# A change to a kernel

A Trainium2 kernel in raw Bass. Each change is traced through the code before it is run; then its result is given, and at the end why.

## The inputs

From the reference program:

~~~python
D_MODEL = 2048
BATCH = 1
SEQ = 512
DEPTH = 1
HEAD_DIM = 64
N_HEADS_A = 16
N_HEADS_B = 16
N_KV_B = 2
REP_B = N_HEADS_B // N_KV_B
D_A = N_HEADS_A * HEAD_DIM
D_B = N_HEADS_B * HEAD_DIM
D_KV_B = N_KV_B * HEAD_DIM
D_MIX = D_A + D_B
IN_COLS = 3 * D_A + D_B + 2 * D_KV_B
N_ALIBI = N_HEADS_A + N_HEADS_B
DILATED_CFG = ((128, 1), (512, 4), (2048, 16))
SWA_WINDOW = 128
BLK = 128
D_FF = -(-(8 * D_MODEL) // (3 * 256)) * 256
EPS = 1e-6
kernel_name = "hybrid_dilated_swa_sink_alibi"
_drawn_inputs = setup_inputs
def setup_inputs(seed: int = 0) -> dict:
    key = jax.random.key(seed)
    ks = jax.random.split(key, 12)
    f32 = jnp.float32
    x = jax.random.normal(ks[0], (BATCH, SEQ, D_MODEL), f32)
    attn_norm = 1.0 + 0.05 * jax.random.normal(ks[1], (DEPTH, D_MODEL), f32)
    w_in = jax.random.normal(ks[2], (DEPTH, D_MODEL, IN_COLS), f32) * D_MODEL ** -0.5
    sinks = 0.5 * jax.random.normal(ks[3], (DEPTH, N_HEADS_B), f32)
    out_norm_a = 1.0 + 0.05 * jax.random.normal(ks[4], (DEPTH, D_A), f32)
    out_norm_b = 1.0 + 0.05 * jax.random.normal(ks[5], (DEPTH, D_B), f32)
    w_out = jax.random.normal(ks[6], (DEPTH, D_MIX, D_MODEL), f32) * D_MIX ** -0.5
    ffn_norm = 1.0 + 0.05 * jax.random.normal(ks[7], (DEPTH, D_MODEL), f32)
    w_gate = jax.random.normal(ks[8], (DEPTH, D_MODEL, D_FF), f32) * D_MODEL ** -0.5
    w_up = jax.random.normal(ks[9], (DEPTH, D_MODEL, D_FF), f32) * D_MODEL ** -0.5
    w_down = jax.random.normal(ks[10], (DEPTH, D_FF, D_MODEL), f32) * D_FF ** -0.5
    final_norm = 1.0 + 0.05 * jax.random.normal(ks[11], (D_MODEL,), f32)
    return {"x": x, "attn_norm": attn_norm, "w_in": w_in, "sinks": sinks,
            "out_norm_a": out_norm_a, "out_norm_b": out_norm_b, "w_out": w_out,
            "ffn_norm": ffn_norm, "w_gate": w_gate, "w_up": w_up, "w_down": w_down,
            "final_norm": final_norm}
def setup_inputs(seed=0):
    import zlib
    import numpy as np
    out = dict(_drawn_inputs(seed))
    spreads = {}
    factors = {}
    for name, (base, spread) in spreads.items():
        noise = np.random.default_rng([zlib.crc32(name.encode()), seed]).standard_normal(out[name].shape)
        drawn = base * np.exp(spread * noise) if base else spread * noise
        out[name] = __import__('jax').numpy.asarray(drawn.astype(out[name].dtype))
    for name, factor in factors.items():
        out[name] = (out[name] * factor).astype(out[name].dtype)
    return out
~~~

## The kernel

This version passes the check below. Parts that the changes do not touch are left out, as marked.

~~~python
import numpy as np
import concourse.bass as bass
from concourse import mybir
from concourse.alu_op_type import AluOpType as ALU
ACT = mybir.ActivationFunctionType
AX_X = mybir.AxisListType.X
F32 = mybir.dt.float32
F32R = mybir.dt.float32r
BYTES = 4
P = 128
SEQ = 512
D = 2048
# ... lines 13 to 17 left out
FF = 5632
EPS = 1e-6
NT = SEQ // P
KD = D // P
NC = D // SEQ
# ... lines 23 to 35 left out
TILES = FF // P
DOUBLES = KD // 4
QUAD = 7
HALF = SEQ // 2
RING_T = 3
ALL_T = DOUBLES * TILES
# ... lines 42 to 46 left out
BANK_PT, BANK_O = 5, 7
# ... lines 48 to 57 left out
BANK_KB, BANK_VB = 2, 3
V1, V5, V6, V7, V3, V2, V4 = range(7)
V_UNITS = 28
V_BANK = ((0, 4), (5, 7), (2, 3), (0, 4), (2, 3), (5, 7), (0, 4))
BANK_Q0, BANK_K0, BANK_QB0, BANK_TURN = 1, 6, 1, 1
EARLY = tuple(("S", j) for j in range(4)) + sum(((("P", i), ("S", 4 + i)) for i in range(12)), ()) + tuple(("S", j) for j in range(16, 28))
WARM = 12
FIRST_SQ = NT
X_LOADED, X_SPILLED, X_BACK = 16, 32, 48
FAST = 7
P1, P5, P7, P6, P4, P2, P3 = range(FAST)
# ... lines 69 to 102 stand in the diff
SEVEN_BANK = (0, 4, 6, 1, 2, 3, 5)
WIDE_ORDER = ((("both", 0, QUAD), ("low", 0, QUAD)), (("low", 0, QUAD), ("both", 0, QUAD)),
              (("both", 0, QUAD), ("low", 0, QUAD)), (("low", 0, 4), ("both", 0, QUAD), ("low", 4, QUAD)))
POSTS = 5
BANK_R2 = 7
# ... lines 108 to 110 left out
E_A = {b: (e, k0) for b, _, _, k0, _, e in S_A}
E_B = {b: (e, k0) for b, _, _, k0, _, e in S_B}
# ... lines 113 to 115 left out
HEAD = [("A", 0, 0), ("A", 1, 3), ("B", 0, 6), ("B", 1, 8)]
def build(nc, x, x_turned, gain_cols, w_in, w_v, sinks, w_out, w_gu, w_down, final_norm, c_dist, c_lnm, c_band, c_slope, c_ident, x_mid, gu_mid, out):
    spot = [(nc.sbuf_base + 63) // 64 * 64]
    def sb(name, shape, dt=F32, at=None):
        place = spot[0] if at is None else at
        size = int(np.prod(shape[1:])) * BYTES
        t = nc.alloc_sbuf_tensor_at(name, shape, dt, offset=place)
        if at is None:
            spot[0] = place + (size + 31) // 32 * 32
        assert place + size <= nc.sbuf_usable_end, name
        ends[name] = place + size
        return t
# ... lines 128 to 148 left out
    place_x = spot[0]
# ... lines 150 to 220 left out
    place_d = place_s
    g_near = sb("g_near", [P, 4, 2, SEQ], at=place_d)
    g_far = [sb(f"g_far{i}", [P, 4, 2, SEQ], at=place_d + 16384 * (i + 1)) for i in range(2)]
    places_f = (place_w + 8192, place_w + 16384, place_s4 + 16384, place_s4 + 24576)
    f_hi = [sb(f"f_hi{r}", [P, 2, SEQ], F32R, at=at) for r, at in enumerate(places_f)]
    f_lo = [sb(f"f_lo{r}", [P, 2, SEQ], F32R, at=at + 4096) for r, at in enumerate(places_f)]
    places_a = [place_x + 24576 + 4096 * r for r in (2, 3, 0, 1)]
    a_hi = [sb(f"a_hi{r}", [P, 2, HALF], F32R, at=at) for r, at in enumerate(places_a)]
    a_lo = [sb(f"a_lo{r}", [P, 2, HALF], F32R, at=at + 2048) for r, at in enumerate(places_a)]
    place_u1 = place_s4 + 32768
    places_b = {("y", 0): (place_w, place_w + 4096), ("x", 0): (place_s4, place_s4 + 4096), ("z", 0): (place_s4 + 8192, place_s4 + 12288),
                ("y", 1): (place_u1, place_u1 + 4096), ("x", 1): (place_x + 12288, place_x + 16384), ("z", 1): (place_ez + 7168, place_x + 20480)}
    fast_raw = {(b, u): [sb(f"fast_{b}{u}{h}", [P, 2, SEQ], at=at) for h, at in enumerate(places)] for (b, u), places in places_b.items()}
    place_m = place_d + 49152
# ... lines 235 to 251 stand in the diff
    raw_loaded = [sem(f"raw_loaded{i}") for i in range(RING)]
    w_hi_done, w_lo_done, w_used = sem("w_hi_done"), sem("w_lo_done"), sem("w_used")
    x_loaded = [sem(f"x_loaded{i}") for i in range(len(X_PARTS))]
    row_loaded = [sem(f"row_loaded{t}") for t in range(NT)]
    x_moved = [sem(f"x_moved{n}") for n in range(NC)]
# ... lines 257 to 277 left out
    ssq_ready, ssq_summed, act_hi_done, act_lo_done = sem("ssq_ready"), sem("ssq_summed"), sem("act_hi_done"), sem("act_lo_done")
    grp_ready, grp_taken, y_done = sem("grp_ready"), sem("grp_taken"), sem("y_done")
    gs_done, silu_done, act_done = sem("gs_done"), sem("silu_done"), sem("act_done")
    s_raw_done, s_sum_done, s_hi_done, s_lo_done = sem("s_raw_done"), sem("s_sum_done"), sem("s_hi_done"), sem("s_lo_done")
    t_loaded = [sem(f"t_loaded{r}") for r in range(RING_T)]
    t_sum_done, t_hi_done, t_lo_done, t_used = sem("t_sum_done"), sem("t_hi_done"), sem("t_lo_done"), sem("t_used")
    prod_ready, bank_taken, folded, post_done = sem("prod_ready"), sem("bank_taken"), sem("folded"), sem("post_done")
    gu_stored = sem("gu_stored")
# ... lines 286 to 290 left out
    fast_loaded = {(b, u): at[2 * u:2 * u + 2] for b, at in (("x", raw_vx), ("y", [sem(f"fast_y_loaded{i}") for i in range(4)]), ("z", raw_vz)) for u in range(2)}
    f_sum_done, f_hi_done, f_lo_done, f_used = sem("f_sum_done"), sem("f_hi_done"), sem("f_lo_done"), sem("f_used")
    a_sum_done, a_hi_done, a_lo_done = sem("a_sum_done"), sem("a_hi_done"), sem("a_lo_done")
    kept, seeded, joined = sem("kept"), sem("seeded"), sem("joined")
    last_ready, gained, added, scaled_act = sem("last_ready"), sem("gained"), sem("added"), sem("scaled_act")
    w_out2 = w_out[0]
    w_down2 = w_down[0]
    x2, out2 = x[0], out[0]
    G_ATTN, G_FFN, G_OUT = 0, KD, 2 * KD
# ... lines 300 to 333 left out
    def x_part(k):
        return next(i for i, (k0, k1) in enumerate(X_PARTS) if k0 <= k < k1)
    def mix_bank(n, q):
        return bank[BANK_SET[n % 2][q]]
    def out_bank(g, n, t):
        return bank[BANK_SET[g * (n % 2)][t]]
    def mix_act(k):
        return (act_hi[:, k, :], act_lo[:, k, :]) if k < 4 else (act2_hi[:, k - 4, :], act2_lo[:, k - 4, :])
    def a_source(c, p, u):
        near, far = g_near[:, 2 * u:2 * u + 2, 0, :], g_far[c % 2][:, 2 * u:2 * u + 2, 0, :]
        if p == P1:
            return near[:, :, 0:HALF]
        if p == P4:
            return far[:, :, HALF:SEQ]
        if p == P2:
            return far[:, :, 0:HALF]
        return g_far[c % 2][:, 2 * u + (p == P7), 1, :].rearrange("p (k c) -> p k c", c=HALF)
# ... lines 351 to 382 stand in the diff
    def two_later(c, p):
        return (c, p + 2) if p + 2 < FAST else (c + 1, p + 2 - FAST)
    def with_bank(blocks, i):
        return max(j for j, b in enumerate(blocks) if b[1] == blocks[i][1]) + 1
# ... lines 387 to 395 left out
    def taken_by(i, gj):
        g = LOOP_G * i + gj
        return 4 * (g + 1) if isinstance(g, int) and g < 2 else 14 * g - 6
# ... lines 399 to 402 left out
        for i, at in ((0, 0), (1, 7 * HALF)):
            yield (four[:, at:at + SEQ], w_gu[bass.ds(g, 1), d, i, :, :].rearrange("o p c -> (o p) c"))
    @block.sync
    def _(sp):
        def load(u4, s, src, first=False):
# ... lines 408 to 460 left out
        for unit in range(15, 21):
# ... lines 462 to 464 left out
        for unit in range(21, 25):
# ... lines 466 to 469 left out
        for unit in range(25, 27):
            load_unit_in(unit)
        for unit in range(27, U_OUT):
# ... lines 473 to 480 left out
        def load_double(i, j):
# ... lines 482 to 484 left out
            sp.wait_ge(t_lo_done, 24 * i + j - 2)
            for dst, src in loads:
                sp.dma_start(dst, src).then_inc(t_loaded[r], 16)
        sp.wait_ge(w_lo_done, U_DOWN)
        for dst, src in double_loads(2, 0, 2):
            sp.dma_start(dst, src).then_inc(t_loaded[2], 16)
# ... lines 491 to 494 left out
                load_double(i, j)
        def load_gu(c, k):
            sp.dma_start(gu_tile(c, k).rearrange("p a c -> p (a c)"), gu_mid[tile_of(c, k), :, :]).then_inc(gu_loaded[k], 16)
        def load_block(b, c, u, h, far, right):
# ... lines 499 to 508 stand in the diff
            sp.dma_start(fast_raw[b, u][h][:, :, :],
                         w_down2[row:row + 256, 512 * n:512 * (n + 1)].rearrange("(k p) c -> p k c", p=P)).then_inc(fast_loaded[b, u][h], 16)
        def load_residual(t):
            sp.dma_start(x_res[t][:, :], x_mid[P * t:P * (t + 1), :]).then_inc(x_moved[t], 16)
# ... lines 513 to 551 stand in the diff
                sp.wait_ge(f_lo_done, v + 1)
                load_block("x", c, u, h, 1, 0)
            if p == P4:
                sp.wait_ge(f_lo_done, v + 1)
                if c < ENDING:
                    load_block("y", c + 1, u, h, 0, 0)
                else:
                    load_rest("y", u, h)
            if p == P3:
                sp.wait_ge(f_lo_done, v + 1)
                if c < ENDING:
                    load_block("z", c + 1, u, h, 1, 1)
                else:
                    load_rest("z", u, h)
            if p == P2:
                sp.wait_ge(f_lo_done, v + 1)
                if c < ENDING:
                    load_block("x", c + 1, u, h, 0, 1)
                elif h == 1:
                    load_residual(2 + u)
            if p == P1:
# ... lines 573 to 580 stand in the diff
                if c < ENDING:
                    for k in (2 * u, 2 * u + 1):
                        load_gu(c + 1, k)
            if (c, p, u, h) == (ENDING, P6, 1, 1):
                sp.wait_ge(a_lo_done, ITEM[c, P1, 1] + 1)
                for n in range(NC):
# ... lines 587 to 592 left out
        for n in range(2):
            cols = slice(512 * n, 512 * (n + 1))
# ... lines 595 to 598 left out
    def _(pe):
        def three(out_ap, st_hi, st_lo, mv_hi, mv_lo, start, stop):
            nc.tensor.matmul(out_ap, st_hi, mv_hi, start=start, stop=False, skip_group_check=True)
            nc.tensor.matmul(out_ap, st_lo, mv_hi, start=False, stop=False, skip_group_check=True)
            return nc.tensor.matmul(out_ap, st_hi, mv_lo, start=False, stop=stop, skip_group_check=True)
        def turn_mix(n):
            pe.wait_ge(grp_taken, 4 * (G_MIX + n) + 4)
            for q in range(NT):
                b = mix_bank(n, q)
                for t in range(NT):
                    mm = nc.tensor.transpose(b[:, P * t:P * (t + 1)], x_mix[n][:, t, P * q:P * (q + 1)], ident[:, :])
                mm.then_inc(xt_ready, 1)
        def spread_r(wide, count, b):
            pe.wait_ge(wide_done, count)
            for t in range(NT):
                mm = nc.tensor.transpose(bank[b][:, P * t:P * (t + 1)], wide[:, t, :], ident[:, :])
            mm.then_inc(rbc_ready, 1)
        def tall_unit(u4, j, b, hh, hl):
            pe.wait_ge(w_lo_done, 4 * u4 + j + 1)
            for k in range(4):
                ws = slice(P * k, P * (k + 1))
                mm = three(bank[b][:, :], w_hi[:, j, ws], w_lo[:, j, ws], hh[:, 4 * j + k, :], hl[:, 4 * j + k, :],
# ... lines 621 to 676 left out
        def mix_unit(n, k):
# ... lines 678 to 681 left out
            for t in range(NT):
# ... lines 683 to 686 left out
                mm = wide_products(t, mix_bank(n, t), ah, al, k, k % 4, k == 0, k == 7)
# ... lines 688 to 690 left out
        def double(j):
            r, (gj, d) = j % RING_T, place_of(0, j)
            pe.wait_ge(t_lo_done, j + 1)
            for banks in ((BOTH, OTHER), (CROSS, SPREAD)) if (gj, d) == (1, 0) else (range(NT),):
                if (gj, d) == (1, 0):
                    pe.wait_ge(s_raw_done, 35 if banks[0] == BOTH else 40)
                for q in range(2):
                    sh, sl = s_hi[2 * d + q], s_lo[2 * d + q]
                    for ti, si, which, h in PRODUCTS:
# ... lines 700 to 702 left out
                        mm = three(b, t_hi[r][:, ti, q, :], t_lo[r][:, ti, q, :], sh[:, si, :], sl[:, si, :],
                                   d == 0 and q == 0 and h == 0, d == DOUBLES - 1 and q == 1)
            mm.then_inc(t_used, 1)
        def double_wide(j):
            r, (g, d) = j % RING_T, (j // DOUBLES, j % DOUBLES)
            pe.wait_ge(t_lo_done, j + 1)
            for kind, i0, i1 in WIDE_ORDER[d]:
                for i in range(i0, i1):
                    ti, si, _ = SEVEN[i]
                    b = bank[SEVEN_BANK[i]]
                    if d == 0 and kind == "both" and g == 2:
                        pe.wait_ge(bank_taken, 4 if i < 4 else i + 1)
                    elif d == 0 and kind == "both":
                        pe.wait_ge(bank_taken, taken_by(0, g - 2) + 2 * (i + 1))
                    for q in range(2):
                        both = s_two[2 * d + q][:, si, :, :].rearrange("p a c -> p (a c)")
                        if kind == "both":
                            mm = nc.tensor.matmul(b[:, :], t_hi[r][:, ti, q, :], both, start=d == 0 and q == 0,
                                                  stop=d == DOUBLES - 1 and q == 1 and i < 4, skip_group_check=True)
                        else:
                            mm = nc.tensor.matmul(b[:, 0:HALF], t_lo[r][:, ti, q, :], both[:, 0:HALF], start=False,
                                                  stop=d == DOUBLES - 1 and q == 1 and i >= 4, skip_group_check=True)
# ... lines 725 to 748 stand in the diff
            pe.wait_ge(a_lo_done, ITEM[c, p, u] + 1)
# ... lines 750 to 756 stand in the diff
            for tp in range(2):
                for i in range(2):
                    ah, al = a_hi[ra][:, i, P * tp:P * (tp + 1)], a_lo[ra][:, i, P * tp:P * (tp + 1)]
                    mm = three(bank_of(c, p, h, tp)[:, :], ah, al, f_hi[rf][:, i, :], f_lo[rf][:, i, :],
                               (c, p, h) not in SEED and u == 0 and i == 0, u == 1 and i == 1)
            return mm
        def rest_unit(q, t, bank_used, first):
            u, ts = q % 2, slice(P * t, P * (t + 1))
            for i in range(2):
                mm = three(bank_used[:, :], r_hi[u][:, i, ts], r_lo[u][:, i, ts], last_hi[q][:, i, :], last_lo[q][:, i, :],
                           first and u == 0 and i == 0, u == 1 and i == 1)
            return mm
        def scores(a, h, blocks):
            kind, odd, _ = HEAD[h]
# ... lines 771 to 776 left out
        def turn_p(a, h, r):
            kind, _, r0 = HEAD[h]
# ... lines 779 to 783 left out
            for kb, qbs, c0 in (PT_A if kind == "A" else PT_B)[r]:
                for n, qb in enumerate(qbs):
                    e, k0 = where[qb]
                    e += P * kb - k0
                    mm = nc.tensor.transpose(bank[BANK_PT][:, c0 + P * n:c0 + P * (n + 1)],
# ... lines 789 to 904 left out
        for _ in range(WARM):
# ... lines 906 to 911 left out
        for g in range(2):
            for s in range(16):
# ... lines 914 to 916 left out
                if g == 1 and s == 2:
                    pe.wait_ge(sq_added, 2 * PAIRS)
                    pe.wait_ge(pt_lo_done, ROUNDS * PAIRS)
                    for kind, b in zip("AB", BANK_SQ):
                        for t in range(NT):
                            mm = nc.tensor.transpose(bank[b][:, P * t:P * (t + 1)], sq_sum[kind][:, P * t:P * (t + 1)], ident[:, :])
                        mm.then_inc(ssq_ready, 1)
# ... lines 924 to 929 left out
        for j in range(ALL_T):
# ... lines 931 to 935 left out
            else:
                double_wide(j)
            if j == 0:
                turn_mix(NC - 1)
# ... lines 940 to 950 stand in the diff
                for t in range(2):
                    mm = rest_unit(2 * i + u, t, last_bank(2 * i + t), False)
                    if u == 1:
                        mm.then_inc(last_ready, 1)
        for m in range(8, 16):
            t, n = LAST[m]
            pe.wait_ge(grp_taken, TAKEN_MIX + m - 7)
            for u in range(2):
                mm = rest_unit(2 * REST_COLS.index(n) + u, t, last_bank(m), True)
            mm.then_inc(last_ready, 1)
    @block.scalar
    def _(act):
        def split(u4, s, wait_slot=True):
# ... lines 964 to 966 left out
            nc.scalar.activation(w_hi[:, s, :], raw[:, s, :], ACT.Copy).then_inc(w_hi_done, 1)
        def x_high(k):
            act.wait_ge(x_loaded[x_part(k)], 16)
            nc.scalar.activation(h_hi[:, k, :], x_first[:, k, :], ACT.Copy,
                                 scale=gains[:, G_ATTN + k:G_ATTN + k + 1]).then_inc(xt_hi_done, 1)
# ... lines 972 to 1371 left out
        def six_groups(i):
            for j in range(8, 32):
# ... lines 1374 to 1376 left out
                elif j % 4 == 2:
# ... lines 1378 to 1381 left out
                if first and j == SPREAD_T + 3:
                    act.wait_ge(rbc_ready, 2)
                    nc.scalar.activation(r2_bc[:, :], bank[BANK_R2][:, :], ACT.Copy).then_inc(rbc_done, 1)
        six_groups(0)
        with act.Fori(1, 7) as i:
            six_groups(i)
# ... lines 1388 to 1407 stand in the diff
            elif p == P3:
                act.wait_ge(fast_loaded["z", u][h], loads_of("z", c, u, h, 1))
            else:
                act.wait_ge(fast_loaded["x", u][h], loads_of("x", c, u, h, 2))
            if v >= F_RING:
                act.wait_ge(f_used, v - F_RING + 1)
            nc.scalar.activation(flat(f_hi[v % F_RING]), flat(src), ACT.Copy).then_inc(f_hi_done, 1)
        def last_high(q):
            b, u, h = REST_RAW[q]
            act.wait_ge(fast_loaded[b, u][h], loads_of(b, CHUNKS, u, h, 1))
            act.wait_ge(f_used, len(UNITS) - F_RING + q // 2 + 1)
            nc.scalar.activation(flat(last_hi[q]), flat(fast_raw[b, u][h]), ACT.Copy).then_inc(f_hi_done, 1)
        def a_high(item):
            c, p, u = item
            i = ITEM[item]
            if p in SUMMED_A:
                act.wait_ge(a_sum_done, A_SUM[item])
            elif p == P1:
                act.wait_ge(act_done, GATE[c, 2 * u + 1])
# ... lines 1427 to 1474 stand in the diff
                    a_high(item)
            else:
                last_high(v + F_AHEAD - len(UNITS))
            for cd, p, h in finished_at(v - 1) if v > 0 else []:
                if cd < ENDING or p < P2:
                    keep(cd, p, h)
# ... lines 1481 to 1513 stand in the diff
            last_high(q)
        def squares_of(m0, count):
            for m in range(m0, m0 + count):
                t, n = LAST[m]
                act.wait_ge(grp_taken, TAKEN_MIX + m + 1)
                act.wait_ge(sq_done, FIRST_SQ + 16 + m)
                nc.scalar.activation(junk_last[:, :], x_res[t][:, 512 * n:512 * (n + 1)], ACT.Square,
# ... lines 1521 to 1523 left out
        act.wait_ge(gained, NC)
        nc.scalar.activation(x_res[NT - 1][:, D // 2:D], o_fin[:, 2:4, :].rearrange("p a c -> p (a c)"), ACT.Copy,
                             scale=inv[:, NT - 1:NT]).then_inc(scaled_act, 1)
        act.wait_ge(scaled_act, 1)
        act.dma_start(out2[P * (NT - 1):SEQ, D // 2:D], x_res[NT - 1][:, D // 2:D]).then_inc(stored, 16)
    @block.vector
    def _(dve):
        def split(u4, s):
            dve.wait_ge(w_hi_done, 4 * u4 + s + 1)
            nc.vector.tensor_tensor(w_lo[:, s, :], raw[:, s, :], w_hi[:, s, :].bitcast(F32), ALU.subtract).then_inc(w_lo_done, 1)
        def x_low(k):
            dve.wait_ge(xt_hi_done, k + 1)
            nc.vector.scalar_tensor_tensor(h_lo[:, k, :], x_first[:, k, :], gains[:, G_ATTN + k:G_ATTN + k + 1],
                                           h_hi[:, k, :].bitcast(F32), ALU.mult, ALU.subtract).then_inc(xt_lo_done, 1)
        def low_half(dst, src, hi, q, count, done):
            dve.wait_ge(q, count)
            nc.vector.tensor_tensor(dst, src, hi.bitcast(F32), ALU.subtract).then_inc(done, 1)
# ... lines 1541 to 1972 left out
        def gate_scaled(c, k):
            dve.wait_ge(gu_loaded[k], gu_loads(c))
            gate = gu_tile(c, k)[:, 0, :]
            nc.vector.tensor_tensor(gate, gate, r2_bc[:, :], ALU.mult).then_inc(gs_done, 1)
        def gate_times_up(c, k):
            dve.wait_ge(silu_done, GATE[c, k])
            gu = gu_tile(c, k)
# ... lines 1980 to 1986 stand in the diff
                dve.wait_ge(fast_loaded["x", u][h], loads_of("x", c, u, h, 1))
                dve.wait_ge(fast_loaded["y", u][h], loads_of("y", c, u, h, 1))
                nc.vector.tensor_tensor(y, x, y, ALU.subtract).then_inc(f_sum_done, 1)
            elif p == P7:
                dve.wait_ge(fast_loaded["z", u][h], loads_of("z", c, u, h, 1))
                nc.vector.tensor_tensor(x, z, x, ALU.subtract).then_inc(f_sum_done, 1)
            elif p == P6:
                dve.wait_ge(f_sum_done, W_SUM[c, P5, u, h])
                nc.vector.tensor_tensor(y, z, y, ALU.subtract).then_inc(f_sum_done, 1)
            else:
                dve.wait_ge(fast_loaded["x", u][h], loads_of("x", c, u, h, 2))
                dve.wait_ge(f_sum_done, W_SUM[c, P6, u, h])
                nc.vector.tensor_tensor(y, y, x, ALU.subtract).then_inc(f_sum_done, 1)
        def a_sum(item):
            c, p, u = item
            if p not in SUMMED_A:
                return
            near, far = g_near[:, 2 * u:2 * u + 2, 0, :], g_far[c % 2][:, 2 * u:2 * u + 2, 0, :]
            a11, a12, a21, a22 = near[:, :, 0:HALF], far[:, :, 0:HALF], near[:, :, HALF:SEQ], far[:, :, HALF:SEQ]
            dst = a_source(c, p, u)
            if p == P5:
                dve.wait_ge(act_done, max(GATE[c, k] for k in (2 * u + 1, 2 * u + 5)))
                nc.vector.tensor_tensor(dst, a21, a22, ALU.add).then_inc(a_sum_done, 1)
            elif p == P6:
                dve.wait_ge(a_sum_done, A_SUM[c, P5, u])
                nc.vector.tensor_tensor(dst, dst, a11, ALU.subtract).then_inc(a_sum_done, 1)
            elif p == P7:
                nc.vector.tensor_tensor(dst, a11, a21, ALU.subtract).then_inc(a_sum_done, 1)
# ... lines 2015 to 2029 stand in the diff
        def a_low(item):
            i = ITEM[item]
            low_half(a_lo[i % A_RING][:, :, :], a_source(*item), a_hi[i % A_RING][:, :, :], a_hi_done, i + 1, a_lo_done)
        def join(p, q, h, needed, op=ALU.add, dst=None):
            dve.wait_ge(joined, needed)
            nc.vector.tensor_tensor(flat(m_sum[p if dst is None else dst][h]), flat(m_sum[p][h]), flat(m_sum[q][h]), op).then_inc(joined, 1)
        def add_block(src, half, n, scale, needed):
            dve.wait_ge(added, needed)
            for tp in range(2):
                t = tp + 2 * half
                xt = x_res[t][:, 512 * n:512 * (n + 1)]
                nc.vector.scalar_tensor_tensor(xt, src[tp], scale[:, t:t + 1], xt, ALU.mult, ALU.add).then_inc(added, 1)
        def sum_of(p, h):
            return [m_sum[p][h][:, tp, :] for tp in range(2)]
        def ending(e):
            if e == 17:
                dve.wait_ge(kept, kept_count(ENDING, P6, 0))
                join(P6, P1, 0, 0)
            if e == 18:
# ... lines 2049 to 2075 stand in the diff
                    gate_times_up(c + 1, k)
            if v + F_AHEAD < len(UNITS):
                f_low(v + F_AHEAD)
                for item in items_at(v + F_AHEAD):
# ... lines 2080 to 2117 stand in the diff
            t, n = LAST[m]
            cols = slice(512 * n, 512 * (n + 1))
            dve.wait_ge(last_ready, m + 1)
            nc.vector.scalar_tensor_tensor(x_res[t][:, cols], last_bank(m)[:, :], r2_sign[:, t:t + 1], x_res[t][:, cols],
                                           ALU.mult, ALU.add).then_inc(grp_taken, 1)
            if t == NT - 1:
                dve.wait_ge(grp_taken, TAKEN_MIX + m + 1)
                nc.vector.tensor_tensor(o_fin[:, n, :], x_res[t][:, cols], g_fin[:, cols], ALU.mult).then_inc(gained, 1)
        def finish_mean(t, squares_done):
# ... lines 2127 to 2129 left out
            nc.vector.tensor_scalar(mean[:, t:t + 1], total[:, t:t + 1], 1.0 / D, EPS, ALU.mult, ALU.add).then_inc(mean_done, 1)
        def finish_rows(t):
            dve.wait_ge(inv_done, 4 + t)
            nc.vector.scalar_tensor_tensor(x_res[t][:, :], x_res[t][:, :], inv[:, t:t + 1], g_fin[:, :],
# ... lines 2134 to 2136 left out
            dve.wait_ge(x_moved[t], X_BACK)
        add_plus(P1, 0, 0)
        last_low(4)
        add_plus(P1, 0, 1)
        last_low(5)
# ... lines 2142 to 2161 stand in the diff
        add_last(7)
        add_plus(P5, 1, 2)
        add_plus(P5, 1, 3)
        dve.wait_ge(gfin_loaded, 16)
        dve.wait_ge(added, 16)
# ... lines 2167 to 2180 left out
        nc.vector.tensor_reduce(total[:, NT - 1:NT], sums[:, NT - 1, 0:NC - 1], AX_X, ALU.add).then_inc(total_done, 1)
        dve.wait_ge(total_done, 6)
        nc.vector.tensor_scalar(ssq[:, 0:1], total[:, NT - 1:NT], 1.0 / D, EPS, ALU.mult, ALU.add).then_inc(total_done, 1)
# ... lines 2184 to 2186 left out
        nc.vector.tensor_scalar(mean[:, NT - 1:NT], sums[:, NT - 1, NC - 1:NC], 1.0 / D, ssq[:, 0:1], ALU.mult, ALU.add).then_inc(mean_done, 1)
# ... lines 2188 to 2192 left out
    def _(pool):
# ... lines 2194 to 2224 left out
        for dst, src in ((band, c_band), (slope, c_slope), (sink, sinks[0, :].partition_broadcast(P))):
# ... lines 2226 to 2237 left out
        for dst, src in ((dist, c_dist), (lnm, c_lnm)):
# ... lines 2239 to 2302 left out
~~~

## The check

Each version is built for the chip and then run in the instruction-level simulator with its race detector on. The run must end, and the outputs must be finite and agree with the reference within bounds. A version can fail by a data race, a semaphore race, a deadlock, NaN or inf, wrong values, a read of memory that it has not written, or a refusal by the build. The simulator fills memory that was never written with NaN and refuses most reads of bytes that still belong to an earlier tile. The race detector takes semaphore waits and drains, with what follows from them, as order. Queue order serves between TensorE's matmuls and transposes, except in the row-tile case below; on another engine it does not order a compute instruction's write after an earlier compute instruction's read, whatever the distance. It also counts as data races, when nothing orders them, two engines on one PSUM bank and 32-partition quadrant, reads included; two matmuls from different row tiles of one tiling mode into one bank and quadrant; and two Pool instructions in which different Q7 cores both read or both write the same 16 partitions, the cores being counted from each operand's start partition. A wait on an engine's compute instruction covers its earlier compute instructions. Most reads of SBUF or PSUM bytes last written under another tensor's name are refused, padding included.

## Change 1, to the kernel above

~~~diff
--- before.py
+++ after.py
@@ -69,34 +69,30 @@
 SUMMED_W, SUMMED_A = (P5, P7, P6, P4), (P5, P7, P6, P3)
 FAST_FROM = "yyxyyxz"
 FAST_BANK = (((0, 4), (6, 1)), ((2, 3), (5, 7)))
-CHUNKS = 4
+CHUNKS = 5
 ENDING = CHUNKS - 1
-PLAIN, REST = -1, CHUNKS
-BLOCKS, REST_BLOCKS = 16, 8
+REST, REST_BLOCKS = CHUNKS, 8
 F_RING, A_RING = 4, 4
 F_AHEAD, SUM_AHEAD = 3, 6
-BANK_FIRST = ((0, 4, 6, 1), (2, 3, 5, 7))
-PLAIN_RAW = [(b, u, h) for b in "yx" for u in range(2) for h in range(2)]
 REST_RAW = [(b, u, h) for b in "yz" for u in range(2) for h in range(2)]
 REST_COLS = (0, 1, 2, 3)
 LAST = [(t, n) for n in REST_COLS for t in (0, 1)] + [(t, n) for t in (2, 3) for n in range(NC)]
 G_MIX = 8
 G_DOWN = G_MIX + NC
 TAKEN_MIX = 4 * G_DOWN
-UNITS = [(PLAIN, n, u, 0) for n in range(NC) for u in range(4)] + [(c, p, u, h) for c in range(CHUNKS) for p in range(FAST) for u in range(2) for h in range(2)]
+UNITS = [(c, p, u, h) for c in range(CHUNKS) for p in range(FAST) for u in range(2) for h in range(2)]
 UNIT_AT = {unit: v for v, unit in enumerate(UNITS)}
 ITEMS = [(c, p, u) for c in range(CHUNKS) for p in range(FAST) for u in range(2)]
 ITEM = {item: i for i, item in enumerate(ITEMS)}
-W_SUM = {unit: i + 1 for i, unit in enumerate([unit for unit in UNITS[BLOCKS:] if unit[1] in SUMMED_W])}
+W_SUM = {unit: i + 1 for i, unit in enumerate([unit for unit in UNITS if unit[1] in SUMMED_W])}
 A_SUM = {item: i + 1 for i, item in enumerate([item for item in ITEMS if item[1] in SUMMED_A])}
-SEEDS = [(0, p, h) for p in (P5, P4, P2, P3) for h in range(2)] + [(c, p, h) for c in range(1, CHUNKS) for p in range(FAST) for h in range(2)]
+SEEDS = [(c, p, h) for c in range(1, CHUNKS) for p in range(FAST) for h in range(2)]
 SEED = {seed: i + 1 for i, seed in enumerate(SEEDS)}
-GATED = [(PLAIN, k) for k in range(8)] + [(c, k) for c in range(CHUNKS) for k in (4, 5, 6, 7, 0, 1, 2, 3)] + [(REST, k) for k in range(4, 8)]
+GATED = [(0, k) for k in range(8)] + [(c, k) for c in range(1, CHUNKS) for k in (4, 5, 6, 7, 0, 1, 2, 3)] + [(REST, k) for k in range(4, 8)]
 GATE = {tile: i + 1 for i, tile in enumerate(GATED)}
-V_LOADS = {"x": (48, 48, 48, 48), "y": (32, 32, 32, 32), "z": (32, 48, 32, 32)}
+V_LOADS = {"x": (16, 16, 16, 16), "y": (0, 0, 0, 0), "z": (32, 48, 32, 32)}
 FIRST_UNIT = [UNIT_AT[c, P1, 0, 0] for c in range(CHUNKS)]
 GATE_SLOT = {4: 14, 5: 15, 6: 16, 7: 17, 0: 18, 1: 19, 2: 20, 3: 21}
-PLAIN_SLOT = {4: 4, 5: 5, 6: 6, 7: 7, 0: 8, 1: 9, 2: 10, 3: 11}
 PRODUCTS = [(1, 6, 0, 0), (4, 0, 0, 1), (0, 4, 1, 0), (6, 3, 1, 1), (2, 5, 2, 0), (3, 1, 2, 1), (5, 2, 3, 0)]
 BOTH, CROSS, OTHER, SPREAD = 0, 1, 2, 3
 SEVEN = [(0, 4, 4), (6, 3, 5), (5, 2, 6), (2, 5, 1), (3, 1, 2), (1, 6, 0), (4, 0, 3)]
@@ -235,17 +231,14 @@
     places_m = ((place_m, place_m + 4096), (place_m + 8192, place_m + 12288), (place_m + 16384, place_att), (place_att + 4096, place_att + 8192),
                 (place_att + 12288, place_x + 8192), (place_x, place_x + 4096), (place_u1 + 8192, place_u1 + 12288))
     m_sum = [[sb(f"m_sum{p}{h}", [P, 2, SEQ], at=at) for h, at in enumerate(places)] for p, places in enumerate(places_m)]
-    places_p = [places_m[0], places_m[2], places_m[3], (place_x + 24576, place_x + 28672)]
-    d_hi = [sb(f"d_hi{u}", [P, 2, SEQ], F32R, at=at[0]) for u, at in enumerate(places_p)]
-    d_lo = [sb(f"d_lo{u}", [P, 2, SEQ], F32R, at=at[1]) for u, at in enumerate(places_p)]
     r_hi = [sb(f"r_hi{u}", [P, 2, SEQ], F32R, at=places_m[5 + u][0]) for u in range(2)]
     r_lo = [sb(f"r_lo{u}", [P, 2, SEQ], F32R, at=places_m[5 + u][1]) for u in range(2)]
     last_hi = [sb(f"last_hi{q}", [P, 2, SEQ], F32R, at=places_f[(len(UNITS) + q // 2) % F_RING] + 4096 * (q % 2)) for q in range(REST_BLOCKS)]
     last_lo = [sb(f"last_lo{q}", [P, 2, SEQ], F32R, at=places_b[b, u][h]) for q, (b, u, h) in enumerate(REST_RAW)]
     x_res = [sb(f"x_res{t}", [P, D], at=at) for t, at in enumerate((place_d, place_d + 8192, place_s4, place_x + 12288))]
-    o_fin = sb("o_fin", [P, NC, SEQ], at=place_d + 16384)
-    g_fin = sb("g_fin", [P, D], at=place_d + 24576)
-    junk_last = sb("junk_last", [P, SEQ], at=place_d + 32768)
+    o_fin = sb("o_fin", [P, NC, SEQ], at=place_d + 32768)
+    g_fin = sb("g_fin", [P, D], at=place_d + 40960)
+    junk_last = sb("junk_last", [P, SEQ], at=place_d + 16384)
     bank = [nc.alloc_psum_tensor(f"bank{i}", [P, 512], F32) for i in range(8)]
     def sem(name):
         return nc.alloc_semaphore(name)
@@ -351,32 +344,29 @@
     def gu_tile(c, k):
         return g_near[:, k, :, :] if k < 4 else g_far[c % 2][:, k - 4, :, :]
     def gu_loads(c):
-        return 16 * (c + 2)
+        return 16 * (c + 1)
     def tile_of(c, k):
-        return 8 * (c + 1) + (k - 4 if c == REST else k)
-    def gate_pair(c, u):
-        return g_near[:, 2 * u:2 * u + 2, 0, :] if u < 2 else g_far[c % 2][:, 2 * u - 4:2 * u - 2, 0, :]
+        return 8 * c + (k - 4 if c == REST else k)
+    def gate_pair(u):
+        return g_far[REST % 2][:, 2 * u:2 * u + 2, 0, :]
     def first_row(c, far, u):
-        return P * (8 * (c + 1) + 4 * far + 2 * u)
+        return P * (8 * c + 4 * far + 2 * u)
     def loads_of(b, c, u, h, nth):
         return 16 * (c * (2 if b == "x" else 1) + nth) + V_LOADS[b][2 * u + h]
-    def plain_loads(v):
-        b, u, h = PLAIN_RAW[v % 8]
-        return V_LOADS[b][2 * u + h] - 32 + 16 * (v // 8 + 1)
     def flat(tile):
         return tile[:, :, :].rearrange("p k c -> p (k c)")
     def bank_of(c, p, h, tp):
         return bank[FAST_BANK[(FAST * c + p) % 2][h][tp]]
     def kept_count(c, p, h):
-        return 16 + 2 * (2 * FAST * c + 2 * p + h + 1)
+        return 2 * (2 * FAST * c + 2 * p + h + 1)
     def seeded_count(c, p, h):
         return 2 * SEED[c, p, h]
     def items_at(v):
         c, p, u, h = UNITS[v]
-        return [(c, p, u)] if c != PLAIN and h == 0 else []
+        return [(c, p, u)] if h == 0 else []
     def finished_at(v):
         c, p, u, h = UNITS[v]
-        return [(c, p, h)] if c != PLAIN and u == 1 else []
+        return [(c, p, h)] if u == 1 else []
     def last_bank(m):
         t, n = LAST[m % 8]
         return bank_of(ENDING, P3 if n > 1 else P2, n % 2, t)
@@ -499,10 +489,6 @@
             row, n = first_row(c, far, u), h + 2 * right
             sp.dma_start(fast_raw[b, u][h][:, :, :],
                          w_down2[row:row + 256, 512 * n:512 * (n + 1)].rearrange("(k p) c -> p k c", p=P)).then_inc(fast_loaded[b, u][h], 16)
-        def load_plain(v):
-            (b, i, j), (_, n, u, _) = PLAIN_RAW[v % 8], UNITS[v]
-            sp.dma_start(fast_raw[b, i][j][:, :, :],
-                         w_down2[256 * u:256 * (u + 1), 512 * n:512 * (n + 1)].rearrange("(k p) c -> p k c", p=P)).then_inc(fast_loaded[b, i][j], 16)
         def load_rest(b, u, h):
             q = REST_RAW.index((b, u, h))
             row, n = FF - 512 + 256 * (q % 2), REST_COLS[q // 2]
@@ -513,39 +499,26 @@
         sp.wait_ge(gu_stored, 16 * 16)
         sp.wait_ge(t_used, ALL_T - 3)
         for k in range(4):
-            load_gu(PLAIN, k)
+            load_gu(0, k)
         sp.wait_ge(t_used, ALL_T - 2)
-        load_plain(0)
-        load_plain(1)
+        for h in range(2):
+            load_block("y", 0, 0, h, 0, 0)
         for k in (4, 5):
-            load_gu(PLAIN, k)
+            load_gu(0, k)
         sp.wait_ge(t_used, ALL_T - 1)
-        load_plain(2)
+        for h in range(2):
+            load_block("y", 0, 1, h, 0, 0)
+        for h in range(2):
+            load_block("x", 0, 0, h, 0, 1)
         for k in (6, 7):
-            load_gu(PLAIN, k)
-        for v in (3, 4, 5):
-            load_plain(v)
+            load_gu(0, k)
         sp.wait_ge(t_used, ALL_T)
-        for v in (6, 7):
-            load_plain(v)
-        for v in range(BLOCKS):
-            sp.wait_ge(f_lo_done, v + 1)
-            if v < 8:
-                load_plain(v + 8)
-            else:
-                b, u, h = PLAIN_RAW[v - 8]
-                load_block(b, 0, u, h, 0, int(b == "x"))
-            if v < 4:
-                sp.wait_ge(gs_done, GATE[PLAIN, 7])
-                load_gu(0, 4 + v)
-            elif v < 8:
-                sp.wait_ge(act_lo_done, 16 + 2)
-                load_gu(0, v - 4)
-            elif v < 12:
-                u, h = (v - 8) // 2, v % 2
+        for h in range(2):
+            load_block("x", 0, 1, h, 0, 1)
+        for u in range(2):
+            for h in range(2):
                 load_block("z", 0, u, h, 1, 1)
-        sp.wait_ge(gu_stored, 16 * TILES)
-        for v in range(BLOCKS, len(UNITS)):
+        for v in range(len(UNITS)):
             c, p, u, h = UNITS[v]
             e = v - FIRST_UNIT[c]
             if p == P7:
@@ -573,8 +546,8 @@
                 sp.wait_ge(gs_done, GATE[c, 3])
                 if c > 0:
                     sp.wait_ge(a_lo_done, ITEM[c - 1, P3, 1] + 1)
-                else:
-                    sp.wait_ge(act_lo_done, 16 + 4)
+                if c + 1 == ENDING:
+                    sp.wait_ge(gu_stored, 16 * TILES)
                 load_gu(c + 1, 4 + e)
             if p == P6 and h == 1:
                 sp.wait_ge(a_sum_done, A_SUM[c, P6, u])
@@ -725,24 +698,6 @@
                     if d == DOUBLES - 1 and i < QUAD - 1 and (kind == "both") == (i < 4):
                         mm.then_inc(prod_ready, 1)
             mm.then_inc(t_used, 1)
-        def plain_unit(v):
-            _, n, u, _ = UNITS[v]
-            rf = v % F_RING
-            pe.wait_ge(f_lo_done, v + 1)
-            if n == 0:
-                pe.wait_ge(act_lo_done, 16 + u + 1)
-            for t in range(NT):
-                if u == 0 and n == 0:
-                    pe.wait_ge(bank_taken, taken_by(0, TILES - 2) + 2 * (t + 1))
-                elif u == 0 and n == 1:
-                    pe.wait_ge(bank_taken, taken_by(0, TILES - 1))
-                elif u == 0:
-                    pe.wait_ge(kept, 4 * (n - 2) + t + 1)
-                ts = slice(P * t, P * (t + 1))
-                for i in range(2):
-                    mm = three(bank[BANK_FIRST[n % 2][t]][:, :], d_hi[u][:, i, ts], d_lo[u][:, i, ts], f_hi[rf][:, i, :], f_lo[rf][:, i, :],
-                               u == 0 and i == 0, u == 3 and i == 1)
-            return mm
         def fast_unit(v):
             c, p, u, h = UNITS[v]
             pe.wait_ge(f_lo_done, v + 1)
@@ -750,7 +705,9 @@
             if u == 0 and (c, p, h) in SEED:
                 pe.wait_ge(seeded, seeded_count(c, p, h))
             elif u == 0 and p == P1:
-                pe.wait_ge(kept, 8 + 2 * (h + 1))
+                pe.wait_ge(bank_taken, taken_by(0, TILES - 2) + 4 * (h + 1))
+            elif u == 0 and p == P5:
+                pe.wait_ge(bank_taken, taken_by(0, TILES - 1))
             elif u == 0:
                 pe.wait_ge(kept, kept_count(c, p - 2, h))
             rf, ra = v % F_RING, ITEM[c, p, u] % A_RING
@@ -940,11 +897,9 @@
             if j == SPREAD_T:
                 pe.wait_ge(bank_taken, 8)
                 spread_r(r2_wide, 2, BANK_R2)
-        for v in range(BLOCKS):
-            plain_unit(v).then_inc(f_used, 1)
-        for v in range(BLOCKS, len(UNITS)):
+        for v in range(len(UNITS)):
             fast_unit(v).then_inc(f_used, 1)
-        pe.wait_ge(act_lo_done, 16 + 6)
+        pe.wait_ge(act_lo_done, 16 + 2)
         for i, n in enumerate(REST_COLS):
             for u in range(2):
                 pe.wait_ge(f_lo_done, len(UNITS) + 2 * i + u + 1)
@@ -1388,20 +1343,14 @@
         def silu(c, k):
             act.wait_ge(gs_done, GATE[c, k])
             nc.scalar.activation(gu_tile(c, k)[:, 0, :], gu_tile(c, k)[:, 0, :], ACT.Silu).then_inc(silu_done, 1)
-        def d_high(u):
-            act.wait_ge(act_done, GATE[PLAIN, 2 * u + 1])
-            nc.scalar.activation(d_hi[u][:, :, :], gate_pair(PLAIN, u), ACT.Copy).then_inc(act_hi_done, 1)
         def r_high(u):
             act.wait_ge(act_done, GATE[REST, 2 * u + 5])
             act.wait_ge(seeded, seeded_count(ENDING, P3, 1))
-            nc.scalar.activation(r_hi[u][:, :, :], gate_pair(REST, 2 + u), ACT.Copy).then_inc(act_hi_done, 1)
+            nc.scalar.activation(r_hi[u][:, :, :], gate_pair(u), ACT.Copy).then_inc(act_hi_done, 1)
         def f_high(v):
             c, p, u, h = UNITS[v]
-            b, i, j = PLAIN_RAW[v % 8] if c == PLAIN else (FAST_FROM[p], u, h)
-            src = fast_raw[b, i][j]
-            if c == PLAIN:
-                act.wait_ge(fast_loaded[b, i][j], plain_loads(v))
-            elif p in SUMMED_W:
+            src = fast_raw[FAST_FROM[p], u][h]
+            if p in SUMMED_W:
                 act.wait_ge(f_sum_done, W_SUM[c, p, u, h])
             elif p == P1:
                 act.wait_ge(fast_loaded["y", u][h], loads_of("y", c, u, h, 1))
@@ -1427,48 +1376,22 @@
             if i >= A_RING:
                 cb, pb, ub = ITEMS[i - A_RING]
                 act.wait_ge(f_used, UNIT_AT[cb, pb, ub, 1] + 1)
-            elif i >= 2:
-                act.wait_ge(f_used, BLOCKS)
             nc.scalar.activation(a_hi[i % A_RING][:, :, :], a_source(c, p, u), ACT.Copy).then_inc(a_hi_done, 1)
-        def keep_plain(n):
-            if n == 2:
-                act.wait_ge(gu_stored, 16 * TILES)
-            if n == 0:
-                act.wait_ge(post_done, POSTS * TILES)
-            act.wait_ge(f_used, 4 * n + 4)
-            for t in range(NT):
-                p = ((P2, P4), (P3, P5))[n // 2][t // 2]
-                nc.scalar.activation(m_sum[p][n % 2][:, t % 2, :], bank[BANK_FIRST[n % 2][t]][:, :], ACT.Copy,
-                                     scale=-1.0 if p == P4 else 1.0).then_inc(kept, 1)
         def keep(c, p, h):
             act.wait_ge(f_used, UNIT_AT[c, p, 1, h] + 1)
-            if (c, p) == (0, P5):
-                act.wait_ge(joined, h + 1)
+            if (c, p) == (0, P2):
+                act.wait_ge(post_done, POSTS * TILES)
+                act.wait_ge(gu_stored, 16 * TILES)
             for tp in range(2):
                 nc.scalar.activation(m_sum[p][h][:, tp, :], bank_of(c, p, h, tp)[:, :], ACT.Copy).then_inc(kept, 1)
         def seed(c, p, h):
-            if c > 0:
-                act.wait_ge(kept, kept_count(*two_before(c, p), h))
-            elif p == P5:
-                act.wait_ge(kept, 16)
-            else:
-                act.wait_ge(kept, kept_count(0, p - 2, h))
-            if (c, p) == (0, P3):
-                act.wait_ge(joined, h + 1)
+            act.wait_ge(kept, kept_count(*two_before(c, p), h))
             for tp in range(2):
                 nc.scalar.activation(bank_of(c, p, h, tp)[:, :], m_sum[p][h][:, tp, :], ACT.Copy).then_inc(seeded, 1)
         def two_before(c, p):
             return (c, p - 2) if p > 1 else (c - 1, p - 2 + FAST)
         def fast_slot(v):
-            c = UNITS[v][0]
-            e = v if c == PLAIN else v - FIRST_UNIT[c]
-            if v in (4, 8, 12, 16):
-                keep_plain(v // 4 - 1)
-            if v == 16:
-                for h in range(2):
-                    seed(0, P5, h)
-            if v == 0:
-                d_high(3)
+            c, e = UNITS[v][0], v - FIRST_UNIT[UNITS[v][0]]
             if v + F_AHEAD < len(UNITS):
                 f_high(v + F_AHEAD)
                 for item in items_at(v + F_AHEAD):
@@ -1481,33 +1404,33 @@
                     c2, p2 = two_later(cd, p)
                     if (c2, p2, h) in SEED:
                         seed(c2, p2, h)
-            for k, slot in (PLAIN_SLOT if c == PLAIN else GATE_SLOT).items():
+            for k, slot in GATE_SLOT.items():
                 if e == slot + 1 and (c + 1, k) in GATE:
                     silu(c + 1, k)
             if (c, e) in ((ENDING, 22), (ENDING, 23)):
                 r_high(e - 22)
             if (c, e) == (ENDING, 26):
-                act.wait_ge(act_lo_done, 16 + 6)
+                act.wait_ge(act_lo_done, 16 + 2)
                 act.dma_start(g_fin[:, :], final_norm.partition_broadcast(P)).then_inc(gfin_loaded, 16)
         nc.scalar.activation(tick[:, 0:8], half[:, :], ACT.Silu).then_inc(tables_loaded, 1)
-        silu(PLAIN, 0)
-        silu(PLAIN, 1)
+        silu(0, 0)
+        silu(0, 1)
         act.wait_ge(t_used, ALL_T - 2)
         f_high(0)
-        d_high(0)
-        silu(PLAIN, 2)
-        silu(PLAIN, 3)
+        act.wait_ge(t_lo_done, ALL_T)
+        a_high(ITEMS[0])
+        silu(0, 2)
+        silu(0, 3)
         f_high(1)
         take_products(7, 1, 0, 4)
         act.wait_ge(t_used, ALL_T)
-        d_high(1)
+        a_high(ITEMS[1])
         take_products(7, 1, 4, QUAD)
-        silu(PLAIN, 4)
-        silu(PLAIN, 5)
+        silu(0, 4)
+        silu(0, 5)
         f_high(2)
-        d_high(2)
-        silu(PLAIN, 6)
-        silu(PLAIN, 7)
+        silu(0, 6)
+        silu(0, 7)
         for v in range(len(UNITS)):
             fast_slot(v)
         for q in range(F_AHEAD, REST_BLOCKS):
@@ -1980,7 +1903,7 @@
             nc.vector.tensor_tensor(gu[:, 0, :], gu[:, 0, :], gu[:, 1, :], ALU.mult).then_inc(act_done, 1)
         def f_sum(v):
             c, p, u, h = UNITS[v]
-            if c == PLAIN or p not in SUMMED_W:
+            if p not in SUMMED_W:
                 return
             x, y, z = (flat(fast_raw[b, u][h]) for b in "xyz")
             if p == P5:
@@ -2015,15 +1938,12 @@
             else:
                 dve.wait_ge(a_sum_done, A_SUM[c, P6, u])
                 nc.vector.tensor_tensor(dst, a12, dst, ALU.subtract).then_inc(a_sum_done, 1)
-        def d_low(u):
-            low_half(d_lo[u][:, :, :], gate_pair(PLAIN, u), d_hi[u][:, :, :], act_hi_done, 16 + u + 1, act_lo_done)
         def r_low(u):
             dve.wait_ge(seeded, seeded_count(ENDING, P3, 1))
-            low_half(r_lo[u][:, :, :], gate_pair(REST, 2 + u), r_hi[u][:, :, :], act_hi_done, 16 + 4 + u + 1, act_lo_done)
+            low_half(r_lo[u][:, :, :], gate_pair(u), r_hi[u][:, :, :], act_hi_done, 16 + u + 1, act_lo_done)
         def f_low(v):
             c, p, u, h = UNITS[v]
-            b, i, j = PLAIN_RAW[v % 8] if c == PLAIN else (FAST_FROM[p], u, h)
-            low_half(flat(f_lo[v % F_RING]), flat(fast_raw[b, i][j]), flat(f_hi[v % F_RING]), f_hi_done, v + 1, f_lo_done)
+            low_half(flat(f_lo[v % F_RING]), flat(fast_raw[FAST_FROM[p], u][h]), flat(f_hi[v % F_RING]), f_hi_done, v + 1, f_lo_done)
         def last_low(q):
             b, u, h = REST_RAW[q]
             low_half(flat(last_lo[q]), flat(fast_raw[b, u][h]), flat(last_hi[q]), f_hi_done, len(UNITS) + q + 1, f_lo_done)
@@ -2049,27 +1969,23 @@
                 dve.wait_ge(kept, kept_count(ENDING, P6, 1))
                 join(P6, P1, 1, 0)
             if e in (19, 20):
-                join(P7, P6, e - 19, 3 + e - 19)
+                join(P7, P6, e - 19, 1 + e - 19)
             if e in (21, 22):
-                join(P6, P5, e - 21, 3 + e - 21)
+                join(P6, P5, e - 21, 1 + e - 21)
             if e in (25, 26):
-                join(P5, P7, e - 25, 5 + e - 25)
+                join(P5, P7, e - 25, 3 + e - 25)
             if e == 27:
                 dve.wait_ge(kept, kept_count(ENDING, P4, 1))
-                join(P7, P4, 0, 5, ALU.subtract, P4)
+                join(P7, P4, 0, 3, ALU.subtract, P4)
         def add_plus(p, half, n):
             add_block(sum_of(p, n % 2), half, n, r2_sign, 0)
         def fast_slot(v):
-            c = UNITS[v][0]
-            e = v if c == PLAIN else v - FIRST_UNIT[c]
-            slots = PLAIN_SLOT if c == PLAIN else GATE_SLOT
-            if v == 0:
-                d_low(3)
+            c, e = UNITS[v][0], v - FIRST_UNIT[UNITS[v][0]]
             if v + SUM_AHEAD < len(UNITS):
                 f_sum(v + SUM_AHEAD)
                 for item in items_at(v + SUM_AHEAD):
                     a_sum(item)
-            for k, slot in slots.items():
+            for k, slot in GATE_SLOT.items():
                 if (c + 1, k) in GATE and e == slot:
                     gate_scaled(c + 1, k)
                 if (c + 1, k) in GATE and e == slot + 2:
@@ -2080,38 +1996,36 @@
                     a_low(item)
             else:
                 last_low(v + F_AHEAD - len(UNITS))
-            if v == 2:
+            if v == 4:
                 post(7, 1)
-            if v == 18:
-                dve.wait_ge(kept, 16)
-                for h in range(2):
-                    join(P3, P5, h, 0, ALU.subtract)
             if (c, e) in ((ENDING, 23), (ENDING, 24)):
                 r_low(e - 23)
             if c == ENDING:
                 ending(e)
-        gate_scaled(PLAIN, 0)
-        gate_scaled(PLAIN, 1)
-        gate_times_up(PLAIN, 0)
-        gate_times_up(PLAIN, 1)
-        gate_scaled(PLAIN, 2)
-        gate_scaled(PLAIN, 3)
+        gate_scaled(0, 0)
+        gate_scaled(0, 1)
+        gate_times_up(0, 0)
+        gate_times_up(0, 1)
+        gate_scaled(0, 2)
+        gate_scaled(0, 3)
         f_low(0)
-        d_low(0)
-        gate_times_up(PLAIN, 2)
-        gate_times_up(PLAIN, 3)
+        a_low(ITEMS[0])
+        gate_times_up(0, 2)
+        gate_times_up(0, 3)
         f_low(1)
-        gate_scaled(PLAIN, 4)
-        gate_scaled(PLAIN, 5)
-        d_low(1)
-        gate_scaled(PLAIN, 6)
-        gate_scaled(PLAIN, 7)
-        gate_times_up(PLAIN, 4)
-        gate_times_up(PLAIN, 5)
+        gate_scaled(0, 4)
+        gate_scaled(0, 5)
+        a_low(ITEMS[1])
+        gate_scaled(0, 6)
+        gate_scaled(0, 7)
+        gate_times_up(0, 4)
+        gate_times_up(0, 5)
         f_low(2)
-        d_low(2)
-        gate_times_up(PLAIN, 6)
-        gate_times_up(PLAIN, 7)
+        a_sum(ITEMS[2])
+        f_sum(4)
+        gate_times_up(0, 6)
+        gate_times_up(0, 7)
+        f_sum(5)
         for v in range(len(UNITS)):
             fast_slot(v)
         def add_last(m):
@@ -2142,20 +2056,20 @@
         dve.wait_ge(added, 4)
         add_last(0)
         add_last(1)
-        dve.wait_ge(joined, 8)
+        dve.wait_ge(joined, 6)
         last_low(6)
         add_plus(P6, 0, 2)
         last_low(7)
         add_last(2)
         add_last(3)
         add_plus(P6, 0, 3)
-        join(P7, P4, 1, 6, ALU.subtract, P4)
+        join(P7, P4, 1, 4, ALU.subtract, P4)
         dve.wait_ge(added, 8)
         add_last(4)
         add_last(5)
         for t in (2, 3):
             dve.wait_ge(x_moved[t], X_BACK)
-        dve.wait_ge(joined, 12)
+        dve.wait_ge(joined, 10)
         add_plus(P4, 1, 0)
         add_plus(P4, 1, 1)
         add_last(6)
~~~

### Trace

1. The diff, in order:
   - Constants: `CHUNKS` 4 to 5, `PLAIN` and `BLOCKS` gone, new `UNITS`, `SEEDS`, `GATED`, `V_LOADS`.
   - SBUF: `d_hi/d_lo` gone; `o_fin`, `g_fin`, `junk_last` moved.
   - Helpers: `gu_loads`, `tile_of`, `gate_pair`, `kept_count`.
   - SP: first loads of y, x, z and gu; the place of the `gu_stored` wait.
   - PE: `plain_unit` gone; P1 and P5 of chunk 0 wait on `bank_taken`.
   - ACT: `keep_plain` and the special seeds gone; `keep(0,P2)` waits on `post_done` and `gu_stored`; new prologue.
   - DVE: new prologue, `post(7,1)` at v==4, join counts lowered by 2.

2. Coverage. `TILES` = 5632/128 = 44. Chunks 0..4 take tiles 0..39, and `tile_of(REST,k)` = 40+k-4 gives 40..43. `first_row(c,far,u)` = 128*(8c+4far+2u); the chunk 4 maximum is 128*38 = 4864, plus 256 rows = 5120 = `FF - 512`. All 5632 rows are covered once.

3. Load counts. y: V_LOADS 0, first load brings 16, and `loads_of("y",0,..,1)` = 16. x: base 16 (the old code's `V_LOADS - 32`), first load 32, `loads_of` = 32. z: the bases are unchanged and each gains 16. gu: k=4 is loaded for chunks 0..4 and REST, six times; `gu_loads(5)` = 96. Consistent.

4. PSUM at the start. P1 of chunk 0 uses banks (0,4) and (6,1), the first four of `SEVEN_BANK`. `taken_by(0,42)` = 582; h=0 waits 586 and h=1 waits 590, at two per bank. P5 uses (2,3),(5,7) and waits `taken_by(0,43)` = 596 = 582+14, all seven. P7 waits kept 2 and 4, the P1 results. Later, `seed(1,P1,h)` waits `kept_count(0,P2,h)`, and (7*1+0)%2 = 1 has the same banks as P2. Every start of a bank follows its evacuation.

5. kept: in units order, (0,P1,0) is 2 and (0,P1,1) is 4; the 16 plain increments are gone from `kept_count` too. `SEED` starts with chunk 1, and `start` is true for chunk 0 only, so no seeded bank is cleared and no chunk 0 bank accumulates on stale bits. Which partial product each `m_sum` holds at the end depends only on adding over chunks; the plain seeds and their two joins leave together.

6. Is DRAM `gu_mid` read before it is stored? SP waits 256 = 16 tiles, then loads chunk 0 (tiles 0..7) and chunk 1 (8..15). Tiles 16 and up are loaded at c=1 P1, but the printed full wait is only for `c + 1 == ENDING`. Before c=1, SP waits `f_lo_done` 28 at P3 of chunk 0. `f_low(27)` waits for `f_high(27)`, issued in ACT slot 24. ACT slot 23 holds `keep(0,P2,0)` with its `gu_stored` wait of 16*TILES, so ACT had passed it. The chain orders the loads.

7. g_far parity. Chunk 0 now uses `g_far[0]` at place_d+16384, loaded after ALL_T-2 and ALL_T-1; the old code loaded the higher `g_far[1]` at those points and `g_far[0]` later. The layout of `s_two` is left out. Each `s_two` of 7*512*4 = 14336 bytes, if laid out in order, puts +16384..+28672 in the d=0 pair and the rest in d=1, both released by then. The ordering is plausible; the left-out lines decide it.

8. End of the kernel. REST is in `g_far[5%2]` = `g_far[1]`, chunk 4 in `g_far[0]`. `g_fin` at +40960 and `o_fin` at +32768 lie in `g_far[1]`; the load of `g_fin` waits `act_lo_done` 18, after both `r_low`. `junk_last` at +16384 lies in chunk 4's buffer, written after `grp_taken` from the last products. `act_hi_done` 17 and 18 match `r_high` with four d increments gone. `last_hi` places: len(UNITS) = 140, 140%4 = 0, as 128%4 was.

9. Joins. Two removed. e=17,18 give 2, e=19,20 wait 1,2, e=21,22 wait 1,2, e=25,26 wait 3,4, e=27 waits 3, then 6, 4 and 10. All are the old ones less 2, and the total of joins reaches 10 as needed.

10. DVE prologue. `f_sum(4)` overwrites y00, read by `f_low(0)`. In between, `a_low(ITEMS[1])` waits on `a_high`, which waited `act_done` 4, issued after `f_low(0)`: covered. `f_sum(5)` overwrites y01, read by `f_low(1)`: `gate_times_up(0,4)` follows silu, which follows `gate_scaled(0,4)`, after `f_low(1)`: covered. `f_sum(6)` overwrites y10, read by `f_low(2)`; no printed wait covers that read. The chunk boundaries have the same pair with only `a_low` between, in slots FIRST-1 and FIRST, so this is an existing in-order DVE relation and not a new shape. It remains a small risk.

11. `a_sum(ITEMS[2])` waits `act_done` 6, issued before it, so no deadlock. ACT's new `t_lo_done` wait of ALL_T needs the last `t_lo`, whose issue lines are left out; DVE reaches its gate work after the doubles, and PE's last doubles do not need `take_products(7,1,..)`.

12. Early writes on shared bytes. `a_hi[0]` at place_x+32768 is now written before post(7,1), after `t_lo_done` ALL_T; `a_hi[1]` after `t_used` ALL_T. z blocks are loaded directly after ALL_T, with z1 at place_ez+7168 and place_x+20480. Do product staging buffers lie there? The tensors are left out. Old `x1` at place_x+12288..20480 and `d_hi[3]` at +24576 were written before post was ordered, so both neighbours were free then.

13. `m_sum[P4]` and `m_sum[P2]` were guarded by `post_done`. `keep(0,P4,0)` waits `f_used` 19, thus `f_lo_done` 19 from DVE slot 15, after post at slot 4: ordered. `m_sum[P2]` has its explicit wait, and P3 comes after the `gu_stored` wait. P5 at place_m+8192 is now kept at slot 7, before either; the old first write there was after `gu_stored`. P1, P7 and P6 places around it were written early by the d tiles. What lived in P5's bytes is left out, so nothing printed shows an overlap.

14. Weighing: every printed count, bank and tile index agrees. The riskiest new accesses are the early keep into `m_sum[P5]` and the early z loads, which no printed line contradicts; the riskiest traced one, the loads of tiles 16 and up, is closed by the `gu_stored` wait in `keep` through `f_hi_done` and `f_lo_done` 28. If it fails, a data race on staging bytes is likeliest. The forecast is a pass.

Verdict before the run: it passes the check (chance of passing: 71 in 100).

### Result

The version failed with a semaphore race.

~~~text
SemaphoreRace: SP (I-1087) increments semaphore 226:gu_loaded4 from 16 to 32 and is not ordered after DVE (I-19140)'s wait for it >= 16, which can be met by SP (I-1070) (incremented it to 16) and also by this update: on hardware the wait may pass after either.
~~~

## Trying a fix

SP's load I-1087 takes `gu_loaded4` from 16 to 32, while DVE's I-19140 waits for the 16 that SP's I-1070 supplied. By `gu_loads`, 16 is chunk 0 and 32 is chunk 1, so the wait is that of `gate_scaled(0, 4)`. In the P1 branch SP waits `gs_done` for `GATE[c, 3]` before `load_gu(c + 1, 4 + e)`. Later chunks gate 4 to 7 first, so that is their last gate, 8(c+1). The new `GATED` orders chunk 0 from 0 to 7, making `GATE[0, 3]` 4: gates 4 to 7, counts 5 to 8, may still be waiting. The repair can order all four loads after chunk 0's last gate, `GATE[0, 7]` = 8. Changing SP's wait does so for `gu_loaded5` to `gu_loaded7` too and keeps the gating order. The other printed uses of `GATE` agree with it.

~~~diff
--- before.py
+++ after.py
@@ -544,5 +544,5 @@
                     load_residual(2 + u)
             if p == P1:
-                sp.wait_ge(gs_done, GATE[c, 3])
+                sp.wait_ge(gs_done, GATE[c, 3 if c > 0 else 7])
                 if c > 0:
                     sp.wait_ge(a_lo_done, ITEM[c - 1, P3, 1] + 1)
~~~

A DVE instruction that reaches `gs_done` 8 follows every chunk 0 gate wait, so all four second loads become ordered. No deadlock is expected: `gate_scaled(0, 7)` stands in the prologue, and its printed inputs are loaded before SP's loop. Later chunks keep their count. What may still show is a fault the first one hid: the early z loads, the early keep into `m_sum[P5]`, or `f_sum(6)` after `f_low(2)`. Those rest partly on left-out lines. Chance of passing: 68 in 100.

The patched version passed the check.

The run confirms that the printed change passes with SP waiting for `gs_done` 8 at chunk 0; the patched version was not run on a chip. The patch cures the fault. It gives up only the freedom to issue chunk 1's loads of tiles 4 to 7 before chunk 0's last gate, and it leaves later chunks' waits as they were. That `f_sum(6)` is ordered after `f_low(2)` is not shown by any printed line.

## Why change 1 failed

The rule comes from the message and the check: a load that raises a semaphore past a count still being waited for must be ordered after that wait, or after the increments which the wait counted. Before the change `GATE[0, 3]` was 16, since chunk 0 gated 4 to 7 first and 3 last, after the eight plain tiles. The same line then covered all four loads.

A chip is exposed too. Chunk 1 goes to `g_far[1]`, so chunk 0's tiles are not overwritten, but SP issues these loads without waiting for chunk 0's loads of tiles 4 to 7 to land. The Trainium skill's DMA page says that two DMAs in flight on one semaphore can fill the count early, so DVE could scale a partly stale tile (timing not run).

The trace in hindsight. No step visited `sp.wait_ge(gs_done, GATE[c, 3])`. Step 3 closed the gu loads on values alone ("`gu_loads(5)` = 96. Consistent"), and step 6 followed the same P1 loads only for `gu_stored`. Evaluating `GATE[c, 3]` under the new `GATED` gives 4 for c = 0, against 16 for chunk 1, and the prologue's `gate_scaled(0, 4)` comes later.

Step 14's "every printed count, bank and tile index agrees" was therefore false.

Step 10 left `f_sum(6)` against the read in `f_low(2)` as a small risk, calling it "an existing in-order DVE relation". On DVE, queue order does not protect an earlier read from a later write, so issue order alone is no argument. The patched version keeps those lines and passed, though the printed lines show nothing that orders them.

The staging-byte data race named as likeliest in step 14 did not appear in the patched version, which has the same accesses. The recounted sums in steps 4, 6, 9 and 13 hold.

To carry over. When a list that numbers semaphore increments is reordered, re-evaluate every wait that indexes it for each chunk. Before a semaphore's next load, check that SP's wait proves either that the consumer's wait for the previous count has passed, or that the increments which it counts have arrived.
